# A change to a kernel

A Trainium2 kernel in Tile. Each change is traced through the code before it is run; then its result is given, and at the end why.

## The inputs

From the reference program:

~~~python
D_MODEL = 1024
BATCH = 1
SEQ = 1024
DEPTH = 1
CHUNK = 64
N_MIXERS = 3
N_LAYERS_A = len(range(0, DEPTH, N_MIXERS))
N_LAYERS_B = len(range(1, DEPTH, N_MIXERS))
N_LAYERS_C = len(range(2, DEPTH, N_MIXERS))
RMS_EPS = 1e-6
D_FF = 4 * D_MODEL
CONV_W = 4
GDN_DK = 128
GDN_DV = 128
GDN_HEADS = D_MODEL // GDN_DK
GDN_QK = GDN_HEADS * GDN_DK
GDN_V = GDN_HEADS * GDN_DV
GDN_CONV_CH = 2 * GDN_QK + GDN_V
GDN_IN = GDN_CONV_CH + GDN_V + 2 * GDN_HEADS
S5_GROUP = 16
S5_GROUPS = D_MODEL // S5_GROUP
S5_STATE = 64
M2_INNER = 2 * D_MODEL
M2_HEAD_DIM = 64
M2_HEADS = M2_INNER // M2_HEAD_DIM
M2_GROUPS = 8
M2_HPG = M2_HEADS // M2_GROUPS
M2_STATE = 128
M2_BC = M2_GROUPS * M2_STATE
M2_CONV_CH = M2_INNER + 2 * M2_BC
M2_IN = M2_INNER + M2_CONV_CH + M2_HEADS
kernel_name = "hybrid_gdn_s5_ssd_trunk"
~~~

The reference program's inputs, by name, type and shape:

~~~text
x: float32 [1, 1024, 1024]
norm_mix_g: float32 [1, 1024]
norm_mlp_g: float32 [1, 1024]
mlp_w1: float32 [1, 1024, 4096]
mlp_w2: float32 [1, 4096, 1024]
gdn_w_in: float32 [1, 1024, 4112]
gdn_conv_w: float32 [1, 4, 3072]
gdn_a_log: float32 [1, 8]
gdn_dt_bias: float32 [1, 8]
gdn_o_norm_g: float32 [1, 128]
gdn_w_out: float32 [1, 1024, 1024]
s5_w_in: float32 [0, 1024, 1024]
s5_lam_re: float32 [0, 64, 64]
s5_lam_im: float32 [0, 64, 64]
s5_log_dt: float32 [0, 64]
s5_b_re: float32 [0, 64, 64, 16]
s5_b_im: float32 [0, 64, 64, 16]
s5_c_re: float32 [0, 64, 16, 64]
s5_c_im: float32 [0, 64, 16, 64]
s5_d: float32 [0, 1024]
s5_w_out: float32 [0, 1024, 2048]
m2_w_in: float32 [0, 1024, 6176]
m2_conv_w: float32 [0, 4, 4096]
m2_conv_b: float32 [0, 4096]
m2_dt_bias: float32 [0, 32]
m2_a_log: float32 [0, 32]
m2_d: float32 [0, 32]
m2_norm_g: float32 [0, 2048]
m2_w_out: float32 [0, 2048, 1024]
final_norm_g: float32 [1024]
~~~

## The kernel

This version passes the check below. Lines that stand in the diff are not repeated here, as marked.

~~~python
from contextlib import ExitStack
import concourse.bass as bass
import concourse.tile as tile
from concourse import mybir
from concourse.masks import make_identity
from concourse._compat import with_exitstack
F32 = mybir.dt.float32
F32R = mybir.dt.float32r
AF = mybir.ActivationFunctionType
ALU = mybir.AluOpType
P = 128
T = 1024
D = 1024
KT = D // P
NT = T // P
H = 8
# ... lines 17 to 22 stand in the diff
    tc: tile.TileContext,
    x, g_mix, g_mlp, w1, w2, w_in, conv_w, a_log, dt_bias, g_o, w_out, g_fin,
    out,
):
    nc = tc.nc
    MUL, ADD, SUB = ALU.mult, ALU.add, ALU.subtract
    x = x[0]
    out = out[0]
    w_in = w_in[0]
    w_out = w_out[0]
# ... lines 33 to 39 stand in the diff
    def ps_gemm(name):
        return ps.tile([P, T], F32, tag="gemm", name=name, bufs=2)
    def ps_tp(name):
        return ps.tile([P, 512], F32, tag="tp", name=name, bufs=2)
    ident = const.tile([P, P], F32, tag="ident", name="ident")
# ... lines 45 to 51 stand in the diff
    gm = const.tile([P, H, NT], F32, tag="gm", name="gm")
    grow_d = dram.tile([H, T], F32, tag="grow_d", name="grow_d")
    def rsqrt_pool(dst, src, n):
        nc.gpsimd.tensor_tensor(out=dst, in0=src, in1=mhalf[:, :n], op=ALU.pow)
    def split(h_ap, l_ap, src, eng):
        if eng == "act":
            nc.scalar.copy(h_ap, src)
        elif eng == "pool":
            nc.gpsimd.tensor_scalar(out=h_ap, in0=src, scalar1=1.0, scalar2=1.0, op0=MUL, op1=MUL)
# ... lines 61 to 82 stand in the diff
        rsqrt_pool(ss[:, 1:2], ss[:, 0:1], 1)
        nc.vector.scalar_tensor_tensor(out=hs, in0=src, scalar=ss[:, 1:2], in1=g_bc, op0=MUL, op1=MUL)
        for q in range(2):
            tp = ps_tp(f"tpn_{name}_{q}")
            for j in range(4):
                kt = 4 * q + j
                nc.tensor.transpose(tp[:, j * P : j * P + P], hs[:, kt * P : kt * P + P], ident)
            dh = dstT[:, 0, 4 * q : 4 * q + 4, t * P : t * P + P]
            dl = dstT[:, 1, 4 * q : 4 * q + 4, t * P : t * P + P]
            tv = tp.rearrange("p (j m) -> p j m", m=P)
            nc.scalar.copy(dh, tv)
            nc.vector.tensor_tensor(out=dl, in0=tv, in1=dh.bitcast(F32), op=SUB)
# ... lines 95 to 112 stand in the diff
        nc.sync.dma_start(nea, a_log.partition_broadcast(P))
        nc.scalar.activation(nea, nea, AF.Exp)
        rab = sp.tile([P, KT, 16], F32, tag="rab", name="rab")
        nc.sync.dma_start(rab, w_in[:, 4096:4112].rearrange("(kt p) m -> p kt m", p=P))
        wab = sp.tile([P, KT, 32], F32R, tag="wab", name="wab")
        split(wab[:, :, 0:16], wab[:, :, 16:32], rab, "dve")
        pab = ps_gemm("pab")
        for half in range(2):
            o = pab[0:32, half * 512 : half * 512 + 512]
            for kt in range(KT):
                for hl in range(2):
                    nc.tensor.matmul(o, wab[:, kt, :], xT[:, hl, kt, half * 512 : half * 512 + 512],
                                     start=(kt == 0 and hl == 0), stop=(kt == KT - 1 and hl == 1))
        abT = sp.tile([32, T], F32, tag="abT", name="abT")
        nc.scalar.copy(abT, pab[0:32, :])
        tab = ps_tp("tab")
        for t in range(NT):
            nc.tensor.transpose(tab[:, t * 32 : t * 32 + 32], abT[:, t * P : t * P + P], ident[0:32, 0:32])
        ab2 = sp.tile([P, NT, 32], F32, tag="ab2", name="ab2")
        nc.scalar.copy(ab2.rearrange("p t c -> p (t c)"), tab[:, 0 : NT * 32])
        tt = sp.tile([P, NT, 16], F32, tag="tt", name="tt")
        nc.vector.tensor_tensor(out=tt, in0=ab2[:, :, 0:16], in1=ab2[:, :, 16:32], op=ADD)
        nc.vector.tensor_tensor(out=tt[:, :, 0:8], in0=tt[:, :, 0:8],
                                in1=dtb.unsqueeze(1).broadcast_to([P, NT, H]), op=ADD)
        nc.vector.tensor_scalar(out=tt[:, :, 8:16], in0=tt[:, :, 8:16], scalar1=-1.0, scalar2=0.0, op0=MUL, op1=ADD)
        ea = sp.tile([P, NT, 16], F32, tag="ea", name="ea")
        ua = sp.tile([P, NT, 16], F32, tag="ua", name="ua")
        la = sp.tile([P, NT, 16], F32, tag="la", name="la")
        ra = sp.tile([P, NT, 16], F32, tag="ra", name="ra")
        nc.vector.tensor_scalar(out=ea, in0=tt, scalar1=-1.0, scalar2=0.0, op0=MUL, op1=ADD)
        nc.vector.tensor_tensor(out=ea, in0=ea, in1=tt, op=ALU.max)
        nc.scalar.activation(ea, ea, AF.Exp, scale=-1.0)
        nc.vector.tensor_scalar(out=ua, in0=ea, scalar1=1.0, scalar2=0.0, op0=ADD, op1=ADD)
        nc.scalar.activation(la, ua, AF.Ln)
        nc.vector.scalar_tensor_tensor(out=ea, in0=ua, scalar=-1.0, in1=ea, op0=ADD, op1=SUB)
        nc.vector.reciprocal(ra, ua)
        nc.vector.tensor_tensor(out=ea, in0=ea, in1=ra, op=MUL)
        nc.vector.tensor_tensor(out=la, in0=la, in1=ea, op=SUB)
        nc.vector.scalar_tensor_tensor(out=la, in0=tt, scalar=0.0, in1=la, op0=ALU.max, op1=ADD)
        gg = sp.tile([P, H, NT], F32, tag="gg", name="gg")
        nc.vector.scalar_tensor_tensor(out=gg.rearrange("p h t -> p t h"), in0=la[:, :, 0:8], scalar=-1.0,
                                       in1=nea.unsqueeze(1).broadcast_to([P, NT, H]), op0=MUL, op1=MUL)
        up = sp.tile([P, P], F32, tag="up", name="up")
        nc.gpsimd.memset(up, 1.0)
        nc.gpsimd.affine_select(out=up, in_=up, pattern=[[1, P]], compare_op=ALU.is_ge, fill=0.0,
                                base=0, channel_multiplier=-1)
        nc.vector.tensor_scalar(out=up[0:64, :], in0=up[0:64, :], scalar1=-1.0, scalar2=0.0, op0=ADD, op1=ADD)
        lo = sp.tile([P, P], F32, tag="lo", name="lo")
        hi = sp.tile([P, P], F32, tag="hi", name="hi")
        nc.vector.memset(lo, 0.0)
        nc.vector.memset(hi, 0.0)
        nc.vector.memset(lo[0:64, :], 1.0)
        nc.vector.memset(hi[64:128, :], 1.0)
        pg = ps_tp("pg")
        gv = gg.rearrange("p h t -> p (h t)")
        for i, m in enumerate((up, lo, hi)):
            nc.tensor.matmul(pg[:, i * 64 : i * 64 + 64], m, gv, start=True, stop=True)
        gs = sp.tile([P, 3, 64], F32, tag="gs", name="gs")
        nc.vector.tensor_copy(gs.rearrange("p a b -> p (a b)"), pg[:, 0:192])
        nc.vector.tensor_copy(gm.rearrange("p h t -> p (h t)"), gs[:, 1])
        nc.vector.scalar_tensor_tensor(out=nb, in0=gs[:, 0].rearrange("p (h t) -> p h t", t=NT), scalar=-1.0,
                                       in1=la[:, :, 8:16].rearrange("p t h -> p h t"), op0=MUL, op1=SUB)
        nc.vector.tensor_tensor(out=kd.rearrange("p h t -> p (h t)"), in0=gs[:, 2],
                                in1=nb.rearrange("p h t -> p (h t)"), op=ADD)
        nc.scalar.activation(kd, kd, AF.Exp)
        nc.vector.tensor_tensor(out=cd.rearrange("p h t -> p (h t)"), in0=gs[:, 1], in1=gs[:, 2], op=ADD)
        nc.scalar.activation(cd, cd, AF.Exp)
        tg = ps_tp("tg")
        nc.tensor.transpose(tg[0:64, 0:P], gs[:, 0], ident)
        gT = sp.tile([64, P], F32, tag="gT", name="gT")
        nc.vector.tensor_copy(gT, tg[0:64, 0:P])
        nc.sync.dma_start(grow_d.rearrange("h (t i) -> (h t) i", i=P), gT)
    gdn = tc.tile_pool(name="gdn", bufs=1)
    gp = gdn.__enter__()
    def conv_silu(pt, ct, name):
        r = gp.tile([P, T], F32, tag="conv", name=f"conv_{name}", bufs=3)
        w = lambda i: pvec[:, i * 24 + ct : i * 24 + ct + 1]
        nc.scalar.activation(r, pt, AF.Copy, scale=w(3))
        for s in (1, 2, 3):
            nc.vector.scalar_tensor_tensor(out=r[:, s:], in0=pt[:, : T - s], scalar=w(3 - s), in1=r[:, s:],
                                           op0=MUL, op1=ADD)
        nc.scalar.activation(r, r, AF.Silu)
        return r
    def decay_rows(h, name):
        gbc = gp.tile([P, NT, P], F32, tag="gbc", name=f"gbc_{name}", bufs=1)
        nc.sync.dma_start(gbc.rearrange("p c i -> p (c i)"), grow_d[h].partition_broadcast(P))
        dm = gp.tile([P, NT, P], F32, tag="dm", name=f"dm_{name}", bufs=2)
        nc.gpsimd.affine_select(out=dm, in_=gbc, pattern=[[0, NT], [1, P]], compare_op=ALU.is_ge, fill=-1e30,
                                base=0, channel_multiplier=-1)
        for c in range(NT):
# ... lines 203 to 214 stand in the diff
            tp = ps_tp(f"tpk{h}_{q}")
            for j in range(4):
                c = 4 * q + j
                nc.tensor.transpose(tp[:, j * P : j * P + P], kc[:, c * P : c * P + P], ident)
            nc.scalar.copy(kn[:, 4 * q : 4 * q + 4, :].rearrange("p c d -> p (c d)"), tp)
        for c in range(NT):
            nc.scalar.activation(sq, kn[:, c, :], AF.Square, accum_out=ssk[:, 0, c : c + 1])
# ... lines 222 to 234 stand in the diff
                c = 4 * q + j
                nc.tensor.matmul(tp[:, j * P : j * P + P], kT[:, c, :], kT[:, c, :], start=True, stop=True)
            s = slice(4 * q, 4 * q + 4)
            nc.vector.tensor_tensor(out=X[:, s, :].rearrange("p c d -> p (c d)"), in0=tp,
                                    in1=dm[:, s, :].rearrange("p c d -> p (c d)"), op=MUL)
        nc.gpsimd.tensor_tensor(out=kn, in0=kn, in1=kd[:, h, :].unsqueeze(2).broadcast_to([P, NT, P]), op=MUL)
        return kT, kn, X
    def invert(p, Xs):
        ud = dram.tile([2, 4, NT, 32, 32], F32, tag="ud", name=f"ud{p}", bufs=2)
# ... lines 244 to 250 stand in the diff
                nc.sync.dma_start(ud[e, b].rearrange("c r i -> r c i"), Xs[e][r, :, r])
# ... lines 252 to 269 stand in the diff
            nc.vector.transpose(Y[32:64, :, 32:64], X[32:64, :, 32:64])
            nc.vector.transpose(Y[64:96, :, 0:32], X[64:96, :, 64:96])
            p1 = ps_tp(f"p1_{p}_{e}").rearrange("p (c a) -> p c a", a=64)
            for c in range(NT):
                for q in range(2):
                    a, b = 64 * q, 64 * q + 32
                    nc.tensor.matmul(p1[b : b + 32, c, 0:32], X[a : a + 32, c, b : b + 32], Y[a : a + 32, c, 0:32],
                                     start=True, stop=True)
            s1 = gp.tile([P, NT, 32], F32, tag="s1", name=f"s1_{p}_{e}", bufs=1)
            for q in range(2):
                b = 64 * q + 32
                nc.scalar.copy(s1[b : b + 32], p1[b : b + 32, :, 0:32])
            p2 = ps_tp(f"p2_{p}_{e}").rearrange("p (c a) -> p c a", a=64)
            for c in range(NT):
                for q in range(2):
                    a, b = 64 * q, 64 * q + 32
                    nc.tensor.matmul(p2[a : a + 32, c, 0:32], s1[b : b + 32, c, :], X[b : b + 32, c, b : b + 32],
                                     start=True, stop=True)
            for q in range(2):
                a, b = 64 * q, 64 * q + 32
                nc.scalar.activation(X[a : a + 32, :, b : b + 32], p2[a : a + 32, :, 0:32], AF.Copy, scale=-1.0)
            nc.vector.transpose(Y[32:64, :, 0:32], X[0:32, :, 32:64])
# ... lines 292 to 307 stand in the diff
        sq = gp.tile([P, P], F32, tag="sq", name=f"sqq{h}", bufs=1)
        for q in range(2):
            tp = ps_tp(f"tpq{h}_{q}")
            for j in range(4):
                c = 4 * q + j
                nc.tensor.transpose(tp[:, j * P : j * P + P], qc[:, c * P : c * P + P], ident)
            for j in range(4):
                c = 4 * q + j
                nc.scalar.activation(sq, tp[:, j * P : j * P + P], AF.Square, accum_out=ssq[:, c : c + 1])
        nc.vector.tensor_scalar(out=ssq, in0=ssq, scalar1=EPS, scalar2=EPS * P, op0=ADD, op1=MUL)
        for q in range(2):
            tp = ps_tp(f"tpqk{h}_{q}")
            for j in range(4):
                c = 4 * q + j
                nc.tensor.matmul(tp[:, j * P : j * P + P], kT[:, c, :], qc[:, c * P : c * P + P], start=True, stop=True)
            s = slice(4 * q, 4 * q + 4)
            nc.vector.tensor_tensor(out=A[:, s, :].rearrange("p c d -> p (c d)"), in0=tp,
                                    in1=A[:, s, :].rearrange("p c d -> p (c d)"), op=MUL)
        for c in range(NT):
            nc.scalar.activation(gbc[:, c, :], gbc[:, c, :], AF.Exp, bias=gm[:, h, c : c + 1])
        nc.vector.tensor_tensor(out=kT, in0=kT, in1=gbc, op=MUL)
        qv = qc.rearrange("p (c i) -> p c i", i=P)
# ... lines 330 to 338 stand in the diff
            tp = ps_tp(f"tpv{h}_{q}")
            for j in range(4):
                c = 4 * q + j
                nc.tensor.transpose(tp[:, j * P : j * P + P], vc[:, c * P : c * P + P], ident)
# ... lines 343 to 360 stand in the diff
                nc.tensor.matmul(ch[:, 0, :], kgT[:, c, :], S, start=True, stop=True)
                R = gp.tile([P, P], F32, tag="R", name=f"R{h}_{c}", bufs=2)
                nc.vector.tensor_tensor(out=R, in0=V[:, c, :], in1=ch[:, 0, :], op=SUB)
            nc.tensor.matmul(ch[:, 1, :], X[:, c, :], R, start=True, stop=True)
            y = gp.tile([P, P], F32, tag="y", name=f"y{h}_{c}", bufs=2)
# ... lines 366 to 372 stand in the diff
                    nc.vector.scalar_tensor_tensor(out=Sn, in0=S, scalar=cd[:, h, c : c + 1], in1=ch[:, 2, :],
                                                   op0=MUL, op1=ADD)
            if c > 0:
                nc.tensor.matmul(po, qd[:, c, :], S, start=True, stop=False)
            nc.tensor.matmul(po, A[:, c, :], y, start=(c == 0), stop=True)
            if c < NT - 1:
# ... lines 379 to 385 stand in the diff
            nc.scalar.activation(sq, on[:, j, :], AF.Square, accum_out=sso[:, 0, j : j + 1])
            if j == 3:
                nc.vector.scalar_tensor_tensor(out=sso[:, 0], in0=sso[:, 0], scalar=1.0 / P,
                                               in1=ssq[:, 4 * q : 4 * q + 4], op0=MUL, op1=ADD)
                rsqrt_pool(sso[:, 1], sso[:, 0], 4)
                nc.vector.tensor_tensor(out=on, in0=on, in1=sso[:, 1].unsqueeze(2).broadcast_to([P, 4, P]), op=MUL)
                tp = ps_tp(f"tpo{h}_{q}")
                for i in range(4):
                    nc.tensor.transpose(tp[:, i * P : i * P + P], on[:, i, :], ident)
                nc.vector.scalar_tensor_tensor(
# ... lines 396 to 473 stand in the diff
                    acc = oT[:, t, :]
                    y = mp.tile([P, D], F32, tag="y", name=f"y{t}", bufs=2)
                    ss = mp.tile([P, 2], F32, tag="ssf", name=f"ssf{t}", bufs=2)
                    nc.scalar.activation(y, acc, AF.Square, accum_out=ss[:, 0:1])
                    nc.vector.tensor_scalar(out=ss[:, 0:1], in0=ss[:, 0:1], scalar1=1.0 / D, scalar2=EPS,
                                            op0=MUL, op1=ADD)
                    rsqrt_pool(ss[:, 1:2], ss[:, 0:1], 1)
                    nc.vector.scalar_tensor_tensor(out=y, in0=acc, scalar=ss[:, 1:2], in1=gx, op0=MUL, op1=MUL)
                    nc.sync.dma_start(out[t * P : t * P + P, :], y)
_INS = [
    ("x", None), ("norm_mix_g", 0), ("norm_mlp_g", 0), ("mlp_w1", None), ("mlp_w2", None), ("gdn_w_in", None),
    ("gdn_conv_w", 0), ("gdn_a_log", 0), ("gdn_dt_bias", 0), ("gdn_o_norm_g", 0), ("gdn_w_out", None),
    ("final_norm_g", None),
]
def kernel(**inputs):
    import numpy as _np
    import concourse.bacc as _bacc
    import concourse.tile as _tile
    from concourse import mybir as _mybir
    from concourse.bass_utils import run_bass_kernel_spmd as _run
    nc = _bacc.Bacc("TRN2", target_bir_lowering=False, num_devices=1, dynamic_dma_scratch_size=1024)
    arrays, args = {}, []
    for name, layer in _INS:
        a = _np.ascontiguousarray(inputs[name])
        arrays[f"in_{name}_dram"] = a
        ap = nc.dram_tensor(f"in_{name}_dram", a.shape, _mybir.dt.from_np(a.dtype), kind="ExternalInput").ap()
        args.append(ap if layer is None else ap[layer])
    o = nc.dram_tensor("out_0_dram", (1, T, D), _mybir.dt.float32, kind="ExternalOutput").ap()
    with _tile.TileContext(nc) as tc:
        trunk_kernel(tc, *args, o)
    r = _run(nc, [arrays], core_ids=[0])
    return r.results[0]["out_0_dram"]
~~~

## The check

Each version is built for the chip and then run in the instruction-level simulator with its race detector on. The run must end, and the outputs must be finite and agree with the reference within bounds. A version can fail by a data race, a semaphore race, a deadlock, NaN or inf, wrong values, a read of memory that it has not written, or a refusal by the build. The simulator fills memory that was never written with NaN and refuses most reads of bytes that still belong to an earlier tile. Tile gives a tile its slot at its first write; tiles of one tag take their slots in the order in which the code first writes them, while other ready work may be reordered; a deadlock over slots is found when the kernel is built.

## Change 1, to the kernel above

~~~diff
--- before.py
+++ after.py
@@ -17,6 +17,10 @@
 FF = 4096
 NF = FF // P
 EPS = 1e-6
+INV_ENG = lambda nc: nc.gpsimd
+NW = 8
+NRAW = 2
+NKK = 12
 @with_exitstack
 def trunk_kernel(
     ctx: ExitStack,
@@ -33,7 +37,7 @@
     w1 = w1[0]
     w2 = w2[0]
     const = ctx.enter_context(tc.tile_pool(name="const", bufs=1))
-    wpool = ctx.enter_context(tc.tile_pool(name="wpool", bufs=2))
+    wpool = ctx.enter_context(tc.tile_pool(name="wpool", bufs=1))
     big = ctx.enter_context(tc.tile_pool(name="big", bufs=1))
     ps = ctx.enter_context(tc.tile_pool(name="ps", bufs=1, space=bass.MemoryType.PSUM))
     dram = ctx.enter_context(tc.tile_pool(name="dram", bufs=1, space=bass.MemoryType.DRAM))
@@ -45,7 +49,7 @@
     make_identity(nc, ident)
     mhalf = const.tile([P, 8], F32, tag="mhalf", name="mhalf")
     nc.gpsimd.memset(mhalf, -0.5)
-    pvec = const.tile([P, 97], F32, tag="pvec", name="pvec")
+    pvec = const.tile([P, 105], F32, tag="pvec", name="pvec")
     nb = const.tile([P, H, NT], F32, tag="nb", name="nb")
     kd = const.tile([P, H, NT], F32, tag="kd", name="kd")
     cd = const.tile([P, H, NT], F32, tag="cd", name="cd")
@@ -61,22 +65,34 @@
         else:
             nc.vector.tensor_copy(h_ap, src)
         nc.vector.tensor_tensor(out=l_ap, in0=src, in1=h_ap.bitcast(F32), op=SUB)
+    def load_split(hi, lo, src, name, eng):
+        raw = wpool.tile(list(hi.shape), F32, tag="raw", name=f"wr_{name}", bufs=NRAW)
+        nc.sync.dma_start(raw, src)
+        split(hi, lo, raw, eng)
     def load_wtile(w, c0, name, eng):
-        raw = wpool.tile([P, KT, P], F32, tag="raw", name=f"raw_{name}")
-        nc.sync.dma_start(raw, w[:, c0 : c0 + P].rearrange("(kt p) m -> p kt m", p=P))
-        hl = wpool.tile([P, 2, KT, P], F32R, tag="whl", name=f"whl_{name}")
-        split(hl[:, 0], hl[:, 1], raw, eng)
-        return hl
-    def gemm_T(pt, hl, act):
+        src = w[:, c0 : c0 + P].rearrange("(kt p) m -> p kt m", p=P)
+        parts = []
+        for i in range(2):
+            hi, lo = (wpool.tile([P, 4, P], F32R, tag="w", name=f"w{j}_{name}_{i}", bufs=NW) for j in "hl")
+            load_split(hi, lo, src[:, i * 4 : i * 4 + 4, :], f"{name}_{i}", eng)
+            parts.append((hi, lo))
+        return parts
+    def load_wrow(src, name, eng, pool, tag, bufs):
+        hi, lo = (pool.tile([P, D], F32R, tag=tag, name=f"w{j}_{name}", bufs=bufs) for j in "hl")
+        for i in range(2):
+            s = slice(i * 512, i * 512 + 512)
+            load_split(hi[:, s], lo[:, s], src[:, s], f"{name}_{i}", eng)
+        return hi, lo
+    def gemm_T(pt, w, act):
         for half in range(2):
             o = pt[:, half * 512 : half * 512 + 512]
+            s = slice(half * 512, half * 512 + 512)
             for kt in range(KT):
-                s = slice(half * 512, half * 512 + 512)
-                nc.tensor.matmul(o, hl[:, 0, kt, :], act[:, 0, kt, s], start=(kt == 0), stop=False)
-                nc.tensor.matmul(o, hl[:, 0, kt, :], act[:, 1, kt, s], start=False, stop=False)
-                nc.tensor.matmul(o, hl[:, 1, kt, :], act[:, 0, kt, s], start=False, stop=(kt == KT - 1))
-    def norm_to_T(src, t, g_bc, dstT, pool, name):
-        hs = pool.tile([P, D], F32, tag="hs", name=f"hs_{name}", bufs=3)
+                hi, lo = (a[:, kt % 4, :] for a in w[kt // 4])
+                nc.tensor.matmul(o, hi, act[:, 0, kt, s], start=(kt == 0), stop=False)
+                nc.tensor.matmul(o, hi, act[:, 1, kt, s], start=False, stop=False)
+                nc.tensor.matmul(o, lo, act[:, 0, kt, s], start=False, stop=(kt == KT - 1))
+    def norm_to_T(src, t, g_bc, dstT, pool, hs, name):
         ss = pool.tile([P, 2], F32, tag="ss", name=f"ss_{name}", bufs=3)
         nc.scalar.activation(hs, src, AF.Square, accum_out=ss[:, 0:1])
         nc.vector.tensor_scalar(out=ss[:, 0:1], in0=ss[:, 0:1], scalar1=1.0 / D, scalar2=EPS, op0=MUL, op1=ADD)
@@ -95,18 +111,43 @@
     xT = big.tile([P, 2, KT, T], F32R, tag="aT", name="xT")
     oT = big.tile([P, NT, D], F32, tag="oT", name="oT")
     with tc.tile_pool(name="setup", bufs=1) as sp:
-        gx = sp.tile([P, D], F32, tag="gx", name="gx")
-        nc.sync.dma_start(gx, g_mix.partition_broadcast(P))
+        xts = []
         for t in range(NT):
-            xt = sp.tile([P, D], F32, tag="xt", name=f"xt_{t}", bufs=4)
+            xt = sp.tile([P, D], F32, tag="xt", name=f"xt_{t}", bufs=NT)
             nc.sync.dma_start(xt, x[t * P : t * P + P, :])
-            norm_to_T(xt, t, gx, xT, sp, f"x{t}")
-        pv = sp.tile([97, P], F32, tag="pv", name="pv")
-        nc.sync.dma_start(pv[0:96, :], conv_w.rearrange("w (c p) -> (w c) p", p=P))
-        nc.sync.dma_start(pv[96:97, :], g_o.rearrange("(o p) -> o p", o=1))
-        tpv = ps_tp("tpv")
-        nc.tensor.transpose(tpv[:, 0:97], pv, ident[0:97, 0:97])
-        nc.vector.tensor_copy(pvec, tpv[:, 0:97])
+            xts.append(xt)
+            if t == 3:
+                pv = sp.tile([105, P], F32, tag="pv", name="pv")
+                nc.sync.dma_start(pv[0:96, :], conv_w.rearrange("w (c p) -> (w c) p", p=P))
+                nc.sync.dma_start(pv[96:97, :], g_o.rearrange("(o p) -> o p", o=1))
+                nc.sync.dma_start(pv[97:105, :], g_mix.rearrange("(o p) -> o p", p=P))
+                tpv = ps_tp("tpv")
+                nc.tensor.transpose(tpv[:, 0:105], pv, ident[0:105, 0:105])
+                nc.vector.tensor_copy(pvec, tpv[:, 0:105])
+        sx = sp.tile([P, 2, NT], F32, tag="sx", name="sx")
+        for g in range(2):
+            for t in range(4 * g, 4 * g + 4):
+                junk = sp.tile([P, D], F32, tag="junk", name=f"junk_{t}", bufs=4)
+                if t % 2 == 0:
+                    nc.scalar.activation(junk, xts[t], AF.Square, accum_out=sx[:, 0, t : t + 1])
+                else:
+                    nc.vector.scalar_tensor_tensor(out=junk, in0=xts[t], scalar=1.0, in1=xts[t], op0=MUL, op1=MUL,
+                                                   accum_out=sx[:, 0, t : t + 1])
+                nc.vector.tensor_scalar(out=sx[:, 0, t : t + 1], in0=sx[:, 0, t : t + 1], scalar1=1.0 / D, scalar2=EPS,
+                                        op0=MUL, op1=ADD)
+                rsqrt_pool(sx[:, 1, t : t + 1], sx[:, 0, t : t + 1], 1)
+                eng = nc.gpsimd if t % 2 == 0 else nc.vector
+                eng.tensor_scalar(out=xts[t], in0=xts[t], scalar1=sx[:, 1, t : t + 1], scalar2=1.0, op0=MUL, op1=MUL)
+            for kt in range(KT):
+                tag = ("tp", "ch")[kt % 2]
+                tp = ps.tile([P, 512], F32, tag=tag, name=f"tpx_{g}_{kt}", bufs=2)
+                for j in range(4):
+                    nc.tensor.transpose(tp[:, j * P : j * P + P], xts[4 * g + j][:, kt * P : kt * P + P], ident)
+                dh = xT[:, 0, kt, g * 512 : g * 512 + 512]
+                dl = xT[:, 1, kt, g * 512 : g * 512 + 512]
+                gk = pvec[:, 97 + kt : 98 + kt]
+                nc.scalar.activation(dh, tp, AF.Copy, scale=gk)
+                nc.vector.scalar_tensor_tensor(out=dl, in0=tp, scalar=gk, in1=dh.bitcast(F32), op0=MUL, op1=SUB)
         dtb = sp.tile([P, H], F32, tag="dtb", name="dtb")
         nea = sp.tile([P, H], F32, tag="nea", name="nea")
         nc.sync.dma_start(dtb, dt_bias.partition_broadcast(P))
@@ -203,12 +244,12 @@
             nc.scalar.activation(dm[:, c, :], dm[:, c, :], AF.Exp, bias=nb[:, h, c : c + 1])
         return gbc, dm
     def k_phase(h):
-        hl = load_wtile(w_in, 1024 + h * P, f"k{h}", "pool")
+        wt = load_wtile(w_in, 1024 + h * P, f"k{h}", "pool")
         pt = ps_gemm(f"pk{h}")
-        gemm_T(pt, hl, xT)
+        gemm_T(pt, wt, xT)
         kc = conv_silu(pt, 8 + h, f"k{h}")
         _, dm = decay_rows(h, f"k{h}")
-        kn = gp.tile([P, NT, P], F32, tag="kk", name=f"kn{h}", bufs=9)
+        kn = gp.tile([P, NT, P], F32, tag="kk", name=f"kn{h}", bufs=NKK)
         ssk = gp.tile([P, 2, NT], F32, tag="ssk", name=f"ssk{h}", bufs=2)
         sq = gp.tile([P, P], F32, tag="sq", name=f"sqk{h}", bufs=1)
         for q in range(2):
@@ -222,13 +263,13 @@
         nc.vector.tensor_scalar(out=ssk[:, 0], in0=ssk[:, 0], scalar1=EPS, scalar2=0.0, op0=ADD, op1=ADD)
         rsqrt_pool(ssk[:, 1], ssk[:, 0], NT)
         nc.vector.tensor_tensor(out=kn, in0=kn, in1=ssk[:, 1].unsqueeze(2).broadcast_to([P, NT, P]), op=MUL)
-        kT = gp.tile([P, NT, P], F32, tag="kk", name=f"kT{h}", bufs=9)
+        kT = gp.tile([P, NT, P], F32, tag="kk", name=f"kT{h}", bufs=NKK)
         for q in range(2):
             tp = ps_tp(f"tpkT{h}_{q}")
             for j in range(4):
                 nc.tensor.transpose(tp[:, j * P : j * P + P], kn[:, 4 * q + j, :], ident)
             nc.scalar.copy(kT[:, 4 * q : 4 * q + 4, :].rearrange("p c d -> p (c d)"), tp)
-        X = gp.tile([P, NT, P], F32, tag="kk", name=f"X{h}", bufs=9)
+        X = gp.tile([P, NT, P], F32, tag="kk", name=f"X{h}", bufs=NKK)
         for q in range(2):
             tp = ps_tp(f"tpkk{h}_{q}")
             for j in range(4):
@@ -244,7 +285,7 @@
         wd = dram.tile([2, 4, NT, 32, 32], F32, tag="wd", name=f"wd{p}", bufs=2)
         us = gp.tile([64, 32, 32], F32, tag="us", name=f"us{p}", bufs=1)
         ws = gp.tile([64, 32, 32], F32, tag="ws", name=f"ws{p}", bufs=1)
-        tm = gp.tile([64, 256], F32, tag="tm", name=f"tm{p}", bufs=1)
+        tm = gp.tile([P, NT * 32], F32, tag="s1", name=f"tm{p}", bufs=1)[0:64]
         for e in range(2):
             for b in range(4):
                 r = slice(32 * b, 32 * b + 32)
@@ -252,18 +293,19 @@
         nc.sync.dma_start(us, ud.rearrange("e b c r i -> (e b c) r i"))
         nc.gpsimd.memset(ws, 0.0)
         nc.gpsimd.memset(ws.rearrange("p r i -> p (r i)")[:, bass.ds(0, 32, 33)], 1.0)
+        tv = tm.rearrange("p c a -> p (c a)") if len(tm.shape) == 3 else tm
         for m in range(31, 0, -1):
             n = 32 - m
-            t3 = tm[:, : m * n].rearrange("p (r i) -> p r i", i=n)
-            nc.vector.tensor_tensor(out=t3, in0=us[:, 0:m, m : m + 1].broadcast_to([64, m, n]),
-                                    in1=ws[:, m : m + 1, m:].broadcast_to([64, m, n]), op=MUL)
-            nc.vector.tensor_tensor(out=ws[:, 0:m, m:], in0=ws[:, 0:m, m:], in1=t3, op=SUB)
+            t3 = tv[:, : m * n].rearrange("p (r i) -> p r i", i=n)
+            INV_ENG(nc).tensor_tensor(out=t3, in0=us[:, 0:m, m : m + 1].broadcast_to([64, m, n]),
+                                      in1=ws[:, m : m + 1, m:].broadcast_to([64, m, n]), op=MUL)
+            INV_ENG(nc).tensor_tensor(out=ws[:, 0:m, m:], in0=ws[:, 0:m, m:], in1=t3, op=SUB)
         nc.sync.dma_start(wd.rearrange("e b c r i -> (e b c) r i"), ws)
         for e in range(2):
             X = Xs[e]
             for b in range(4):
                 r = slice(32 * b, 32 * b + 32)
-                nc.sync.dma_start(X[r, :, r], wd[e, b].rearrange("c r i -> r c i"))
+                back = nc.sync.dma_start(X[r, :, r], wd[e, b].rearrange("c r i -> r c i"))
             Y = gp.tile([P, NT, 64], F32, tag="Y", name=f"Y{p}_{e}", bufs=1)
             nc.gpsimd.memset(Y[0:32, :, 32:64], 0.0)
             nc.vector.transpose(Y[0:32, :, 0:32], X[0:32, :, 0:32])
@@ -292,16 +334,16 @@
             p3 = ps_tp(f"p3_{p}_{e}").rearrange("p (c a) -> p c a", a=64)
             for c in range(NT):
                 nc.tensor.matmul(p3[64:128, c, :], X[0:64, c, 64:128], Y[0:64, c, :], start=True, stop=True)
-            s3 = gp.tile([P, NT, 64], F32, tag="s3", name=f"s3_{p}_{e}", bufs=1)
-            nc.scalar.copy(s3[64:128], p3[64:128])
+            nc.scalar.copy(Y[64:128], p3[64:128])
             p4 = ps_tp(f"p4_{p}_{e}").rearrange("p (c a) -> p c a", a=64)
             for c in range(NT):
-                nc.tensor.matmul(p4[0:64, c, :], s3[64:128, c, :], X[64:128, c, 64:128], start=True, stop=True)
+                nc.tensor.matmul(p4[0:64, c, :], Y[64:128, c, :], X[64:128, c, 64:128], start=True, stop=True)
             nc.scalar.activation(X[0:64, :, 64:128], p4[0:64], AF.Copy, scale=-1.0)
+        return back
     def q_phase(h, kT):
-        hl = load_wtile(w_in, h * P, f"q{h}", "pool")
+        wt = load_wtile(w_in, h * P, f"q{h}", "pool")
         pt = ps_gemm(f"pq{h}")
-        gemm_T(pt, hl, xT)
+        gemm_T(pt, wt, xT)
         qc = conv_silu(pt, h, f"q{h}")
         gbc, A = decay_rows(h, f"q{h}")
         ssq = gp.tile([P, NT], F32, tag="ssq", name=f"ssq{h}", bufs=2)
@@ -330,9 +372,9 @@
         nc.vector.tensor_tensor(out=qv, in0=qv, in1=gbc, op=MUL)
         return qv, A, ssq
     def v_phase(h):
-        hl = load_wtile(w_in, 2048 + h * P, f"v{h}", "pool")
+        wt = load_wtile(w_in, 2048 + h * P, f"v{h}", "pool")
         pt = ps_gemm(f"pv{h}")
-        gemm_T(pt, hl, xT)
+        gemm_T(pt, wt, xT)
         vc = conv_silu(pt, 16 + h, f"v{h}")
         V = gp.tile([P, NT, P], F32, tag="V", name=f"V{h}", bufs=2)
         for q in range(2):
@@ -343,18 +385,18 @@
             nc.scalar.copy(V[:, 4 * q : 4 * q + 4, :].rearrange("p c d -> p (c d)"), tp)
         return V
     def g_phase(h):
-        hl = load_wtile(w_in, 3072 + h * P, f"g{h}", "pool")
+        wt = load_wtile(w_in, 3072 + h * P, f"g{h}", "pool")
         pt = ps_gemm(f"pg{h}")
-        gemm_T(pt, hl, xT)
-        sg = gp.tile([P, T], F32, tag="sg", name=f"sg{h}", bufs=1)
+        gemm_T(pt, wt, xT)
+        sg = gp.tile([P, T], F32, tag="sg" if h < H - 1 else "us", name=f"sg{h}", bufs=1)
         nc.scalar.activation(sg, pt, AF.Silu)
         return sg
     def scan(h, kgT, kdec, X, qd, A, V, ssq, sg):
         S = None
         on = None
         for c in range(NT):
-            ch = ps.tile([P, 3, P], F32, tag="ch", name=f"ch{h}_{c}", bufs=1)
-            po = ps.tile([P, P], F32, tag="po", name=f"po{h}_{c}", bufs=1)
+            ch = ps.tile([P, 4, P], F32, tag="ch", name=f"ch{h}_{c}", bufs=2)
+            po = ch[:, 3, :]
             if c == 0:
                 R = V[:, 0, :]
             else:
@@ -366,7 +408,7 @@
             nc.scalar.copy(y, ch[:, 1, :])
             if c < NT - 1:
                 nc.tensor.matmul(ch[:, 2, :], kdec[:, c, :], y, start=True, stop=True)
-                Sn = gp.tile([P, P], F32, tag="S", name=f"S{h}_{c}", bufs=3)
+                Sn = gp.tile([P, P], F32, tag="S", name=f"S{h}_{c}", bufs=4)
                 if c == 0:
                     nc.vector.tensor_copy(Sn, ch[:, 2, :])
                 else:
@@ -379,7 +421,7 @@
                 S = Sn
             j, q = c % 4, c // 4
             if j == 0:
-                on = gp.tile([P, 4, P], F32, tag="on", name=f"on{h}_{q}", bufs=1)
+                on = gp.tile([P, 4, P], F32, tag="on", name=f"on{h}_{q}", bufs=2)
                 sso = gp.tile([P, 2, 4], F32, tag="sso", name=f"sso{h}_{q}", bufs=2)
             nc.scalar.copy(on[:, j, :], po)
             sq = gp.tile([P, P], F32, tag="sq", name=f"sqo{h}_{c}", bufs=1)
@@ -396,78 +438,92 @@
                     out=oT[:, 4 * q : 4 * q + 4, h * P : h * P + P], in0=tp.rearrange("p (t m) -> p t m", m=P),
                     scalar=pvec[:, 96:97], in1=sg[:, q * 512 : q * 512 + 512].rearrange("p (t m) -> p t m", m=P),
                     op0=MUL, op1=MUL)
-    for p in range(H // 2):
-        ks = [k_phase(2 * p + e) for e in range(2)]
-        invert(p, [k[2] for k in ks])
-        for e in range(2):
-            h = 2 * p + e
-            kT, kn, X = ks[e]
-            qd, A, ssq = q_phase(h, kT)
-            V = v_phase(h)
-            sg = g_phase(h)
-            scan(h, kT, kn, X, qd, A, V, ssq, sg)
+            yield
+    ks = {0: k_phase(0), 1: k_phase(1)}
+    invert(0, [ks[0][2], ks[1][2]])
+    for h in range(H - 2):
+        ks[h + 2] = k_phase(h + 2)
+        if h % 2 == 1:
+            last = invert((h + 1) // 2, [ks[h + 1][2], ks[h + 2][2]])
+        kT, kn, X = ks.pop(h)
+        qd, A, ssq = q_phase(h, kT)
+        V = v_phase(h)
+        sg = g_phase(h)
+        for _ in scan(h, kT, kn, X, qd, A, V, ssq, sg):
+            pass
+    scans = []
+    qv = {}
+    for h in (H - 2, H - 1):
+        qd, A, ssq = q_phase(h, ks[h][0])
+        qv[h] = (qd, A, v_phase(h), ssq)
+    for h in (H - 2, H - 1):
+        scans.append(scan(h, *ks[h], *qv[h], g_phase(h)))
+    for _ in zip(*scans):
+        pass
+    hT = big.tile([P, 2, KT, T], F32R, tag="aT", name="hT")
+    gx = gp.tile([P, D], F32, tag="gbc", name="gx2", bufs=1)
+    nc.sync.dma_start(gx, g_mlp.partition_broadcast(P))
+    def load_wo(k, tag, bufs):
+        return load_wrow(w_out[k * P : k * P + P, :], f"o{k}", "act", gp, tag, bufs)
+    with tc.issue_after(last.ins):
+        wo = [load_wo(k, "kk", NKK) for k in range(6)]
+    for t in range(NT):
+        ov = oT[:, t, :].rearrange("p (k m) -> p k m", m=P)
+        oh = []
+        for i in range(2):
+            oh.append([wpool.tile([P, 4, P], F32R, tag="w", name=f"oh{t}_{i}_{j}", bufs=NW) for j in range(2)])
+            split(*oh[i], ov[:, 4 * i : 4 * i + 4, :], "act")
+        acc = oT[:, t, :]
+        res = nc.sync.dma_start(acc, x[t * P : t * P + P, :])
+        if t == 0:
+            with tc.issue_after(res.ins):
+                wo += [load_wo(6, "conv", 3), load_wo(7, "V", 2)]
+        pt = ps_gemm(f"pm{t}")
+        for n in range(2):
+            o = pt[:, n * 512 : n * 512 + 512]
+            s = slice(n * 512, n * 512 + 512)
+            for k in range(KT):
+                nc.tensor.matmul(o, oh[k // 4][0][:, k % 4, :], wo[k][0][:, s], start=(k == 0), stop=False)
+                nc.tensor.matmul(o, oh[k // 4][0][:, k % 4, :], wo[k][1][:, s], start=False, stop=False)
+                nc.tensor.matmul(o, oh[k // 4][1][:, k % 4, :], wo[k][0][:, s], start=False, stop=(k == KT - 1))
+        nc.vector.tensor_tensor(out=acc, in0=acc, in1=pt, op=ADD)
+        hs = gp.tile([P, D], F32, tag="dm", name=f"hs{t}", bufs=2)
+        norm_to_T(acc, t, gx, hT, gp, hs, f"h{t}")
     gdn.__exit__(None, None, None)
-    hT = big.tile([P, 2, KT, T], F32R, tag="aT", name="hT")
-    with tc.tile_pool(name="proj", bufs=1) as pp:
-        gx = pp.tile([P, D], F32, tag="gx2", name="gx2")
-        nc.sync.dma_start(gx, g_mlp.partition_broadcast(P))
-        wo = []
-        for k in range(KT):
-            raw = wpool.tile([P, D], F32, tag="raw", name=f"raw_o{k}")
-            nc.sync.dma_start(raw, w_out[k * P : k * P + P, :])
-            hl = pp.tile([P, 2, D], F32R, tag="wo", name=f"wo{k}", bufs=KT)
-            split(hl[:, 0], hl[:, 1], raw, "act")
-            wo.append(hl)
-        for t in range(NT):
-            oh = pp.tile([P, 2, KT, P], F32R, tag="oh", name=f"oh{t}", bufs=2)
-            ov = oT[:, t, :].rearrange("p (k m) -> p k m", m=P)
-            split(oh[:, 0], oh[:, 1], ov, "act")
-            acc = oT[:, t, :]
-            nc.sync.dma_start(acc, x[t * P : t * P + P, :])
-            pt = ps_gemm(f"pm{t}")
-            for n in range(2):
-                o = pt[:, n * 512 : n * 512 + 512]
-                s = slice(n * 512, n * 512 + 512)
-                for k in range(KT):
-                    nc.tensor.matmul(o, oh[:, 0, k, :], wo[k][:, 0, s], start=(k == 0), stop=False)
-                    nc.tensor.matmul(o, oh[:, 0, k, :], wo[k][:, 1, s], start=False, stop=False)
-                    nc.tensor.matmul(o, oh[:, 1, k, :], wo[k][:, 0, s], start=False, stop=(k == KT - 1))
-            nc.vector.tensor_tensor(out=acc, in0=acc, in1=pt, op=ADD)
-            norm_to_T(acc, t, gx, hT, pp, f"h{t}")
     B = 2
     with tc.tile_pool(name="mlp", bufs=1) as mp:
         gx = mp.tile([P, D], F32, tag="gx3", name="gx3")
         nc.sync.dma_start(gx, g_fin.partition_broadcast(P))
+        def hidden(f):
+            w = load_wtile(w1, f * P, f"w1_{f}", "act")
+            wt2 = load_wrow(w2[f * P : f * P + P, :], f"w2_{f}", "pool", mp, "w2", 8)
+            pt = ps_gemm(f"pf{f}")
+            gemm_T(pt, w, hT)
+            hd = mp.tile([P, 2, T], F32R, tag="hid", name=f"hid{f}", bufs=4)
+            for half in range(2):
+                s = slice(half * 512, half * 512 + 512)
+                r = mp.tile([P, 512], F32, tag="r", name=f"r{f}_{half}", bufs=4)
+                nc.scalar.activation(r, pt[:, s], AF.Relu)
+                nc.vector.tensor_tensor(out=r, in0=r, in1=r, op=MUL)
+                split(hd[:, 0, s], hd[:, 1, s], r, "act")
+            return hd, wt2
+        ahead = [hidden(0)]
         for fb in range(NF // B):
-            hid, w2t = [], []
-            for b in range(B):
-                f = fb * B + b
-                hl = load_wtile(w1, f * P, f"w1_{f}", "act")
-                raw = mp.tile([P, D], F32, tag="raw2", name=f"raw2_{f}", bufs=2)
-                nc.sync.dma_start(raw, w2[f * P : f * P + P, :])
-                wl = mp.tile([P, 2, D], F32R, tag="w2hl", name=f"w2hl_{f}", bufs=3)
-                split(wl[:, 0], wl[:, 1], raw, "pool")
-                w2t.append(wl)
-                pt = ps_gemm(f"pf{f}")
-                gemm_T(pt, hl, hT)
-                hd = mp.tile([P, 2, T], F32R, tag="hid", name=f"hid{f}", bufs=4)
-                for half in range(2):
-                    s = slice(half * 512, half * 512 + 512)
-                    r = mp.tile([P, 512], F32, tag="r", name=f"r{f}_{half}", bufs=4)
-                    nc.scalar.activation(r, pt[:, s], AF.Relu)
-                    nc.vector.tensor_tensor(out=r, in0=r, in1=r, op=MUL)
-                    split(hd[:, 0, s], hd[:, 1, s], r, "act")
-                hid.append(hd)
+            while len(ahead) < B + 1 and fb * B + len(ahead) < NF:
+                ahead.append(hidden(fb * B + len(ahead)))
+            hid = [a[0] for a in ahead[:B]]
+            w2t = [a[1] for a in ahead[:B]]
+            del ahead[:B]
             for t in range(NT):
                 for n in range(2):
                     s = slice(n * 512, n * 512 + 512)
-                    tag = ("tp", "ch", "tp", "po")[(2 * t + n) % 4]
-                    p2 = ps.tile([P, 512], F32, tag=tag, name=f"p2_{fb}_{t}_{n}", bufs=2 if tag == "tp" else 1)
+                    tag = ("tp", "ch")[n]
+                    p2 = ps.tile([P, 512], F32, tag=tag, name=f"p2_{fb}_{t}_{n}", bufs=2)
                     for b in range(B):
                         m = slice(t * P, t * P + P)
-                        nc.tensor.matmul(p2, hid[b][:, 0, m], w2t[b][:, 0, s], start=(b == 0), stop=False)
-                        nc.tensor.matmul(p2, hid[b][:, 0, m], w2t[b][:, 1, s], start=False, stop=False)
-                        nc.tensor.matmul(p2, hid[b][:, 1, m], w2t[b][:, 0, s], start=False, stop=(b == B - 1))
+                        nc.tensor.matmul(p2, hid[b][:, 0, m], w2t[b][0][:, s], start=(b == 0), stop=False)
+                        nc.tensor.matmul(p2, hid[b][:, 0, m], w2t[b][1][:, s], start=False, stop=False)
+                        nc.tensor.matmul(p2, hid[b][:, 1, m], w2t[b][0][:, s], start=False, stop=(b == B - 1))
                     acc = oT[:, t, s]
                     nc.vector.tensor_tensor(out=acc, in0=acc, in1=p2, op=ADD)
                 if fb == NF // B - 1:
~~~

### Trace

1. The hunks in order.
 - New constants: NW=8, NRAW=2, NKK=12 and `INV_ENG`.
 - `wpool` default bufs drop to 1. `pvec` grows to 105 columns.
 - Weight loading uses tags `raw` (2 x 2 KiB) and `w` (8 x 2 KiB). `gemm_T` takes (hi, lo) pairs. `norm_to_T` takes `hs` as an argument.
 - Setup keeps eight `xt` tiles, scales them in place, and transposes through tags `tp` and `ch`.
 - The k tiles use NKK slots. In `invert`, `tm` moves to tag `s1`, the products move to GPSIMD, `s3` becomes `Y[64:128]`, and `back` is returned.
 - `sg` of the last head uses tag `us`. `po` becomes `ch[:, 3, :]`, with `ch` at two slots. `S` has 4 slots and `on` 2. `scan` yields.
 - The head loop is skewed, with the last two scans zipped. The output projection runs inside `gdn`, and the MLP computes one hidden tile ahead.

2. PSUM space. `gemm` is 2 x 2 banks, `tp` 2 and `ch` 2, which makes 8. `[P, 4, P]` F32 is 2048 bytes, exactly one bank. It fits.

3. SBUF space is tight, so it is added in bytes, with small tiles rounded to 32.
 - const: 512+32+448+1024 = 2016. wpool: 4096+16384 = 20480. big: 65536+32768 = 98304.
 - gdn: conv 12288, gbc 4096, dm 8192, kk 49152, V 8192, sg 4096, us 4096, ws 4096, s1 1024, Y 2048, sq 512, R 1024, y 1024, S 2048, on 4096, and ssk/ssq/sso/ss 128+64+64+96. Sum 106336.
 - Total 227136. The Trainium skill gives 224 KiB active per partition, 229376 bytes, less the descriptor scratch. Its usual 16 KiB scratch would leave about 208 KiB, yet the passing version already needs about 219 thousand bytes, so `dynamic_dma_scratch_size=1024` must shrink it. With 1024 reserved, about 228 thousand remain and about 1,000 are spare. It fits narrowly.
 - The `mlp` pool needs about 84 KiB, less than `gdn`.

4. Setup values. `pv[97:105, :]` receives g_mix as [8, 128]. After the transpose, `pvec[:, 97 + kt]` on partition p holds g[128*kt+p], matching the feature rows of `tpx`. For g=1, kt=7, j=3 the source is `xts[7]` columns 896..1023 and the target columns are 512..1023. `pvec` is written at t == 3, before its first read. `sx[:, 0, t]` is written by `accum_out`, then scaled, then read by `rsqrt_pool`. The vector form multiplies x by x and accumulates. No printed line shows the builder's treatment of `accum_out` on `scalar_tensor_tensor`; this remains a small uncertainty. GPSIMD touches only SBUF here.

5. Does `po` inside the `ch` bank lose its partial sum? By the Trainium skill, a `first_mm` matmul clears the written-bits of the whole bank on the quadrants it writes, so a start on `ch[:, 1]` or `ch[:, 2]` between the two `po` matmuls, all of them on 128 partitions, would turn the second into an overwrite.
 - c=0: `A` alone with `start=(c == 0)`; no partial sum exists.
 - c=1..6: starts on ch0, ch1 and ch2 come first, then `po, qd` start, then `po, A` without start.
 - Could the `qd` matmul, which needs only S, be hoisted? ch0 is read by vector into R, ch1 by scalar into y, ch2 by vector into Sn, all written before `qd`. Same-bank accesses of two engines in a tile are serialized, so `qd` follows those three reads, hence the three starts.
 - c=7: ch0 and ch1, with their reads, precede. A live `ch` tile of the other zipped scan is in the other slot. The next tile in a slot waits for the `on` copy of `po`. The sum survives.

6. Zipped scans and slots. `S` first writes run S6_0, S7_0, S6_1, S7_1, S6_2. The fifth needs one of the four slots free, and S6_0 is read last by `po` at c=1, earlier in code. R and y have two slots and no tile outlives its step. `on` holds on6_0 and on7_0, then on6_1 once one of these has had its transposes. `zip` runs both bodies eight times; nothing follows the last yield.

7. Do the last heads run out of slots before the scans?
 - `dm`: A6 and A7, two of two; k7's is freed once X7 is formed. `V`: V6 and V7.
 - `conv`: q6, v6, q7, v7 over three slots. v6 is freed by its transposes into V6, and slots are taken from a free pool, so v7 takes that one while q6 and q7 stay. No wait on a zipped scan arises.
 - `sg6` takes `sg`, and `sg7` takes `us`, whose last reader is in `invert(3)` at h=5. Both are 4096 bytes.
 - `kk`: at h=0, k0..k2 take 9. k3 takes the rest or reuses k0's. At the end k6 and k7 hold 6.

8. The output weights. Six rows ask for 12 `kk` tiles: six can start, the rest wait for the scans. Their `raw` tiles come after g7's in code, and the scans issue no DMA, so a blocked sync queue starves nothing the scans need. Rows 6 and 7 use two `conv` and two `V` slots; one `conv` slot is freed by v7's transposes, the others by the scans. `issue_after(res.ins)` puts their DMAs behind a DMA that waits only on the `oh` splits, and those need `w` slots rather than rows 6 and 7. No cycle. `wo[6]` is appended before the t=0 matmuls. `hs` in `dm` and `gx` in `gbc` come after their old holders.

9. `invert`. `tm` is [64, 256]; the largest product is m*n = 16*16 = 256. `len(tm.shape)` is 2, so `tv = tm`. The copy into `Y[64:128]` overwrites values read by p1 earlier; Tile orders write after read. p3 reads only `Y[0:64]`, and p4 reads what the copy wrote. Pairs are (0,1), then h=1 -> (2,3), 3 -> (4,5), 5 -> (6,7), each before its `q_phase` needs kT and its scan X.

10. MLP. fb=0 computes f=0,1,2; fb=1 adds 3,4; fb=15 holds 30 and adds 31, stopping at 32. At most three `hid` and six `w2` are live against 4 and 8. The fifth `hid` waits for block 0, whose matmuls come earlier in code. In `gemm_T`, kt=0..3 index part 0 and 4..7 part 1, matching the DMA slices. `hT` waits for xT's last reader, g7.

11. Weighing. No line leads to a failure. The riskiest new access is the `po` group sharing its bank with three other starts; the scalar copy of `ch[:, 1, :]` and the vector read of `ch[:, 2, :]` ahead of it close it. Remaining doubts are the narrow SBUF margin and the vector accumulator form. The forecast is a pass.

Verdict before the run: it passes the check (chance of passing: 82 in 100).

### Result

The version passed the check.

## Why change 1 passed

A near version deadlocked:

~~~text
DeadlockException: Deadlock detected!
Tile wl_o3_5328 (needed by I-5329, InstDMACopy from kernel.py::69) is waiting for a slot of tag 'kk' of pool 'gdn' (bufs=12); all of that tag's slots are held by X6_3426, X7_3934, kT6_3413, kT7_3921, kn6_3387, kn7_3895, wh_o0_5315, wh_o1_5320, wh_o2_5325, wl_o0_5313, wl_o1_5318, wl_o2_5323.
Tile on7_0_5061 (needed by I-5063, InstTensorCopy from kernel.py::416) is waiting for a slot of tag 'on' of pool 'gdn' (bufs=1); all of that tag's slots are held by on6_0_5048.
Tile ch6_2_5096 (needed by I-5097, InstMatmult from kernel.py::393) is waiting for a slot of tag 'ch' of pool 'ps' (bufs=2); all of that tag's slots are held by ch7_0_5053, ch7_1_5081.
[cut]
~~~

From that version to this one (the hunks that bear on the fault; 7 others are left out):

~~~diff
--- before.py
+++ after.py
@@ -412,5 +422,5 @@
             j, q = c % 4, c // 4
             if j == 0:
-                on = gp.tile([P, 4, P], F32, tag="on", name=f"on{h}_{q}", bufs=1)
+                on = gp.tile([P, 4, P], F32, tag="on", name=f"on{h}_{q}", bufs=2)
                 sso = gp.tile([P, 2, 4], F32, tag="sso", name=f"sso{h}_{q}", bufs=2)
             nc.scalar.copy(on[:, j, :], po)
~~~

The most fragile place is the pair of zipped scans, `for _ in zip(*scans)`, where both heads draw on the tags `on` and `ch`. What keeps it right is `tag="on", ... bufs=2`.

With one slot, the near version's message gives a cycle:
- on7_0 waits for on6_0's slot.
- on6_0 is released only after its `j == 3` transposes, at c=3, and scan 6 is stopped at ch6_2.
- ch6_2 waits because ch7_0 and ch7_1 hold both `ch` slots.
- ch7_0 cannot be released, because `po = ch[:, 3, :]` and `nc.scalar.copy(on[:, j, :], po)` must first write on7_0.

The second `on` slot gives on7_0 its own place, so ch7_0 is released. The later on6_1 needs one of the two slots free, and on6_0 is finished at c=3 of scan 6.

The rule comes from the message and the slot facts: a tile waits until a slot of its tag is free. The wait of wl_o3 for `kk` follows from the same stall, since the six k tiles are released by the scans.

The kernel before the change had one `on` slot too, but ran each scan to its end before the next. The seven hunks left out of the diff are likely not needed to break this cycle; they are not printed, and the `on` edit alone was not run.

On a chip. No chip run of this version is shown, and a pass in the simulator leaves that open.

The trace in hindsight. Step 6 decided it: "`on` holds on6_0 and on7_0", one slot per running head, though it did not trace the link back through `ch`.

False steps:
- Step 3, "the passing version already needs about 219 thousand bytes": 219328 is the total with the `gdn` pool, but with `proj` (98400) it is 223264. The conclusion about the scratch stands.
- Step 4, for j=3 "the target columns are 512..1023": that is the whole group; j=3 lands in 896..1023.

Step 3 inferred the scratch size, and step 4 left the accumulator form open. The pass settles that the 227136 bytes fit in the build and that the vector `accum_out` is accepted. Step 11 ranked the `po` bank sharing above the slot cycle that the near version met.

To carry over. When two generator loops are interleaved over shared slot tags, check that each tag whose tile spans several steps has a slot per running loop, and follow what its waiting first write keeps held in other tags.
